# A change to a kernel

A Trainium2 kernel in raw Bass. Each change is traced through the code before it is run; then its result is given, and at the end why.

## The inputs

From the reference program:

~~~python
D_MODEL = 1024
BATCH = 1
SEQ = 1024
DEPTH = 2
GRID_W = 64
CTX_LEN = 256
D_MIX = 1024
HEAD_DIM = 64
EPS = 1e-6
A_GROUPS = 4
A_WIDTH = A_GROUPS * HEAD_DIM
CHUNK = 128
B_HEADS = 8
B_KV_HEADS = 2
B_GROUP = B_HEADS // B_KV_HEADS
B_WIDTH = B_HEADS * HEAD_DIM
B_KV_WIDTH = B_KV_HEADS * HEAD_DIM
Q_BLOCK = 128
ATTN_SCALE = HEAD_DIM ** -0.5
ROPE_THETA = 10000.0
HALF_ROT = HEAD_DIM // 2
ROPE_FREQS = HALF_ROT // 2
C_HEADS = 4
C_WIDTH = C_HEADS * HEAD_DIM
M_CHUNK = 128
F_BIAS_LO = 3.0
F_BIAS_HI = 6.0
SPLIT_SIZES = (A_WIDTH, A_WIDTH, A_WIDTH,
               B_WIDTH, B_KV_WIDTH, B_KV_WIDTH, B_WIDTH,
               C_WIDTH, C_WIDTH, C_WIDTH, C_WIDTH, C_WIDTH, 4 * C_HEADS)
D_IN = 3 * A_WIDTH + 2 * B_WIDTH + 2 * B_KV_WIDTH + 5 * C_WIDTH + 4 * C_HEADS
DEPTH_2 = 1
GLA_HEADS = 4
GLA_DK = 128
GLA_DV = 256
GLA_RANK = 16
GLA_TAU = 16.0
GLA_CHUNK = 64
GLA_QK = GLA_HEADS * GLA_DK
GLA_V = GLA_HEADS * GLA_DV
RET_HEADS = 4
RET_DK = 128
RET_DV = 256
def setup_inputs(seed=0):
    out = dict(first_inputs(seed))
    for name, value in second_inputs(seed + 1).items():
        if name != "x":
            out[name + "_2"] = value
    return out
def setup_inputs(seed=0):
    import zlib
    import numpy as np
    out = dict(_drawn_inputs(seed))
    spreads = {}
    factors = {'b_s': 8.0,
     'g_q': 8.0,
     'g_k': 8.0,
     'g_head': 5.52,
     'b_router_group_2': 3.547,
     'b_router_expert_2': 3.763}
    for name, (base, spread) in spreads.items():
        noise = np.random.default_rng([zlib.crc32(name.encode()), seed]).standard_normal(out[name].shape)
        drawn = base * np.exp(spread * noise) if base else spread * noise
        out[name] = __import__('jax').numpy.asarray(drawn.astype(out[name].dtype))
    for name, factor in factors.items():
        out[name] = (out[name] * factor).astype(out[name].dtype)
    return out
~~~

## The kernel

This version passes the check below. Parts that the changes do not touch are left out, as marked.

~~~python
from contextlib import ExitStack
import itertools
import numpy as np
import concourse.bass as bass
from concourse import mybir
F32 = mybir.dt.float32
I32 = mybir.dt.int32
U32 = mybir.dt.uint32
ALU = mybir.AluOpType
ACT = mybir.ActivationFunctionType
AX = mybir.AxisListType.X
NC_T = 2
NL_T = 8
NT = NC_T + NL_T
T = NT * 128
# ... lines 16 to 25 left out
        self.sem, self.step, self.n, self.at, self.counted = sem, step, 0, {}, False
    def by(self, *key):
        self.n += self.step
        assert self.at.setdefault(key, self.n) == self.n, key
        return self.sem, self.step
    def of(self, *key):
        return self.sem, (self.at[key] if self.counted else self.at.get(key, 1))
# ... lines 33 to 39 left out
    def seq(self, e, ins):
        self.n += 1
        ins.then_inc(self.sem, 1)
        e.wait_ge(self.sem, self.n)
# ... lines 44 to 60 left out
        ins = e.matmul(out, l, r, start=(i == 0), stop=(i == n - 1))
    return ins
def turn(e, pairs, idn):
    for o, i in pairs:
        ins = e.transpose(o, i, idn)
    return ins
def tile(t):
    return slice(t * 128, (t + 1) * 128)
# ... lines 69 to 72 left out
        self.arena, self.at = arena, 0
# ... lines 74 to 85 left out
def lockstep(units):
    units = list(units)
    while units:
        units = [u for u in units if next(u, units) is not units]
def rounds(units):
    units = list(units)
    while units:
        units = [u for u in units if next(u, units) is not units]
# ... lines 94 to 103 left out
class Blocks:
# ... lines 105 to 107 left out
    def order(self):
# ... lines 109 to 116 left out
    before = None
# ... lines 118 to 121 left out
        before = u
    next(before, None)
    next(before, None)
def program(nc, I, out):
    with ExitStack() as ctx:
        arena = ctx.enter_context(nc.sbuf_tensor("arena", [128, ARENA], F32))
# ... lines 128 to 135 left out
        def signal(name, step=1):
# ... lines 137 to 145 left out
        P = [psum[:, i, :] for i in range(8)]
# ... lines 147 to 152 left out
        vo, ao, go = own("vector_step"), own("scalar_step"), own("gpsimd_step")
# ... lines 154 to 163 left out
        ident, ones, sel4, bsel, small = al(128), al(128), al(4, 128), al(128), al(64)
# ... lines 165 to 173 left out
        def ada_later(l):
            return [(0, 4), (0, 5)] + [(1, g) for g in range(6)] if l == 0 else [(2, g) for g in range(12)]
# ... lines 176 to 199 left out
        proj, turned, prod = signal("pe_projected"), signal("pe_turned"), signal("pe_multiplied")
        acop, aexp, arst = signal("a_copied"), signal("a_exponentials"), signal("a_rstd")
        vsta, vcop, vmul = signal("v_statistics"), signal("v_copied"), signal("v_products")
# ... lines 203 to 225 left out
        bcop = signal("a_block_copied")
        bsum = signal("v_block_sums")
        xsum = signal("g_row_sums")
        wsum = signal("v_weight_sums")
        def pe_block(e, f, n, i):
            pair, wk, w, T = f.sets[n]
# ... lines 232 to 274 left out
        def a_block_first(e, f, n):
# ... lines 276 to 278 left out
            e.activation(f.temps[0], P[f.banks[0]][:, 0:f.cols], ACT.Copy).then_inc(*bcop.by(f.key, n, 1))
        def a_block_corner(e, f, n):
            e.wait_ge(*part.of(f.key, n, 2))
            e.activation(f.dst(e, n, 11), P[f.banks[0]][:, 0:f.cols], ACT.Copy).then_inc(*bcop.by(f.key, n, 11))
        def v_blocks(e, f, ns):
            c = f.cols
            c1, u2, u3 = f.temps
            Yb, Zb, Wb = [P[b][:, 0:c] for b in f.banks[1:]]
            for n in ns:
                e.wait_ge(*bcop.of(f.key, n, 1))
                e.wait_ge(*part.of(f.key, n, 6))
                if n:
                    e.wait_ge(*bsum.of(f.key, n - 1, 12))
                e.tensor_tensor(u2, Yb, c1, ALU.add).then_inc(*bsum.by(f.key, n, "u2"))
                yield
                e.wait_ge(*part.of(f.key, n, 7))
                e.tensor_tensor(u3, Yb, c1, ALU.add).then_inc(*bsum.by(f.key, n, "u3"))
                yield
                e.wait_ge(*bsum.of(f.key, n, "u3"))
                e.tensor_tensor(f.dst(e, n, 22), Zb, u3, ALU.add).then_inc(*bsum.by(f.key, n, 22))
                yield
                e.wait_ge(*part.of(f.key, n, 4))
                e.tensor_tensor(f.dst(e, n, 21), Wb, u3, ALU.add).then_inc(*bsum.by(f.key, n, 21))
                yield
                e.wait_ge(*part.of(f.key, n, 3))
                e.tensor_tensor(f.dst(e, n, 12), Zb, u2, ALU.add).then_inc(*bsum.by(f.key, n, 12))
# ... lines 305 to 307 left out
        def v_weight_sums(e, wk, w, T, plain, freed=None):
# ... lines 309 to 313 left out
            e.tensor_tensor(T[0], w[:, lo, R], w[:, lo, L], ALU.subtract).then_inc(*wsum.by(wk, 1))
# ... lines 315 to 318 left out
            e.tensor_tensor(T[1], w[:, hi, R], T[0], ALU.subtract).then_inc(*wsum.by(wk, 2))
# ... lines 320 to 323 left out
            e.tensor_tensor(T[2], w[:, hi, L], T[1], ALU.subtract).then_inc(*wsum.by(wk, 4))
# ... lines 325 to 373 left out
        def a_setup(e):
            e.wait_ge(*cv_in.of(1))
            e.wait_ge(*vmul.of("eps"))
            for i in range(2):
                if i:
                    e.wait_ge(*vmul.of("silu", 0))
                e.activation(ctmp, cvec[:, i], ACT.Exp, scale=-1.0).then_inc(*aexp.by("silu", i))
# ... lines 381 to 396 left out
        def pe_ada(e, n, g, pad, bank):
            w = weight(("ada", n, g), 512)
            e.wait_ge(*w_ready(("ada", n, g)))
            e.wait_ge(*gmul.of("pad", 1 if (n, g) in ((0, 4), (0, 5)) else n))
            for s in range(2):
                for j in range(4):
                    ins = e.matmul(bank[32 * j:32 * j + 32, :], pad_of(pad, 2 * j + s), w[:, 2 * j + s, :],
                                   start=(s == 0), stop=(s == 1))
            ins.then_inc(*proj.by("ada", n, g))
        def v_ada_row(e, n, g, mrow, bank):
            e.wait_ge(*proj.of("ada", n, g))
            if ada_before(n, g):
                e.wait_ge(*turned.of("ada", *ada_before(n, g)))
            e.tensor_copy(mrow, bank.rearrange("p (j c) -> p j c", j=4)).then_inc(*vcop.by("ada", n, g))
        def a_ada_row(e, n, g, mrow, bank):
            e.wait_ge(*proj.of("ada", n, g))
            if ada_before(n, g):
                e.wait_ge(*turned.of("ada", *ada_before(n, g)))
            e.activation(mrow, bank.rearrange("p (j c) -> p j c", j=4), ACT.Copy).then_inc(*acop.by("ada", n, g))
        def pe_ada_turn(e, n, g, mrow, bank, copied):
            e.wait_ge(*copied.of("ada", n, g))
            turn(e, [(bank[:, tile(j)], mrow[:, j, :]) for j in range(4)], ident).then_inc(*turned.by("ada", n, g))
        def v_ada_mod(e, n, g, bank):
            dst = (MODs[0], MODs[1], MOD2)[n]
            e.wait_ge(*turned.of("ada", n, g))
            d_ = dst[:, 4 * g:4 * g + 4, :]
            vo.seq(e, e.tensor_reduce(d_, bank.rearrange("p (a j x) -> p a x j", a=4, j=4)[:, :, 0:2, :], AX, ALU.add))
            e.tensor_tensor(d_, d_, bc(badd[n][:, 4 * g:4 * g + 4], 2), ALU.add).then_inc(*vmul.by("ada", n, g))
        al.at = top
# ... lines 426 to 430 left out
        al.at = keep + 18212
        n_ss = al(NT)
        bc1, bu2, bu3 = al(256), al(256), al(256)
        al.at = keep + 9252
# ... lines 435 to 468 left out
        def v_am(e, l):
            M = mod_of(l)
            e.wait_ge(*vmul.of("ada", l, (3, 5, 11)[l]))
# ... lines 472 to 493 left out
        def a_norm_stats(e, t):
            e.wait_ge(*rows_in[t].of("in", 0))
            ao.seq(e, e.activation(xnT[:, :, tile(t)], Y[:, t, :].rearrange("p (k x) -> p k x", k=8), ACT.Square,
                                   accum_out=n_ss[:, t:t + 1]))
# ... lines 498 to 517 left out
        al.at = keep
# ... lines 519 to 621 left out
        def a_gm(e, l):
# ... lines 623 to 643 left out
            for p in range(1, NT // 2 + 1):
# ... lines 645 to 664 left out
                for t in ts:
                    if t - 2 in tiles_of(l):
                        e.wait_ge(*vmul.of("gmy", l, t - 2))
                    if t >= 2:
                        e.wait_ge(*(bsum.of(f.key, gm_set(t, 1), 21) if t % 2 else bcop.of(f.key, gm_set(t, 1), 11)))
# ... lines 670 to 700 left out
        def v_gm_tile(e, l, t):
            x_ = vu[:, t % 4, :]
            v4 = x_[:, 0:256].rearrange("p (g d) -> p g d", g=4)
            t1, t2, t3, t4, st = t1a[:, t % 2, :], t2a[:, t % 2, :], t3a[:, t % 2, :], t4a[:, t % 2, :], sta[:, t % 2, :]
# ... lines 705 to 707 left out
            else:
                n = gm_set(t, 0)
                e.wait_ge(*bsum.of(("gm", l), n, 22 if t % 2 else 12))
                e.wait_ge(*(bsum.of(("gm", l), n, 21) if t % 2 else bcop.of(("gm", l), n, 11)))
# ... lines 712 to 745 left out
            e.tensor_reduce(st[:, 4:8], q4, AX, ALU.add).then_inc(*vsta.by("gm", l, t))
            yield
            e.wait_ge(*arst.of("gm", l, t))
            e.tensor_tensor(v4, v4, bc(st[:, 4:8], 64), ALU.mult).then_inc(*vmul.by("gmn", l, t))
# ... lines 750 to 767 left out
        def v_gm(e, l):
            f = gm_blocks(l)
            if l == 0:
# ... lines 771 to 774 left out
                e.wait_ge(*turned.of("ada", 0, 3))
            gates, units = [v_weight_sums(e, ("in", l, g), weight(("in", l, g), 512), parts(bT[g]),
# ... lines 777 to 824 left out
        al.at = keep
        KV, kT, qT = al(NT, 256), al(2, T), al(4, T)
# ... lines 827 to 833 left out
        def qk_sets(l):
            m, sets = len(qk_pairs(l)), []
            for j in range(m - 2):
                sets += [("q", j, j), ("z", j, j)]
            sets += [("q", m - 2, m - 2), ("q", m - 1, m - 1), ("z", m - 1, m - 1), ("z", m - 2, m)]
            return sets + [("s", j, m + 1 + j) for j in range(m)]
        def qk_at(l, kind, p):
            j = p - qk_pairs(l)[0]
            return [k[0:2] for k in qk_sets(l)].index((kind, j))
        def qk_last(l, kind):
            return max(n for n, k in enumerate(qk_sets(l)) if k[0] == kind)
        def qk_pair(l, n):
            return qk_pairs(l)[qk_sets(l)[n][1]]
        def k_order(l):
            return qk_pairs(l) + ([] if l == 0 else [0])
        def k_window(l, p):
            i, m = k_order(l).index(p), len(qk_pairs(l))
            return qk_at(l, "q", p) + 1 if i < m - 1 else 2 * m + i - (m - 1)
        def k_before(l, t, step):
            order = [u for p in k_order(l) for u in (2 * p, 2 * p + 1)]
            i = order.index(t) - step
            return order[i] if i >= 0 else None
        def k_slot(l, t):
            return 2 * (k_order(l).index(t // 2) % 2) + t % 2
        def z_before(l, t):
            order = [qk_pair(l, n) for n, k in enumerate(qk_sets(l)) if k[0] == "z"]
            i = order.index(t // 2)
            return 2 * order[i - 1] + t % 2 if i else None
        def in_window(l, n):
            sets, q = qk_sets(l), qk_pairs(l)
            gates = [t for p in q for kind in "zs" if qk_at(l, kind, p) + 1 == n < len(sets) for t in (2 * p + 1, 2 * p)]
            kind = sets[n - 1][0] if gates else None
            return ([p for p in k_order(l) if k_window(l, p) == n], [p for p in q if qk_at(l, "q", p) + 1 == n],
                    [p for p in q if qk_at(l, "q", p) + 2 == n], kind, gates)
        def turns_in(l, n):
            return ([p for p in k_order(l) if k_window(l, p) + 2 == n], [p for p in qk_pairs(l) if qk_at(l, "q", p) + 3 == n])
# ... lines 870 to 883 left out
        def qk_blocks(l):
            sets, m = qk_sets(l), len(qk_pairs(l))
# ... lines 886 to 894 left out
            def first(e, i):
                g, last = ("gm", l), gm_set(NT - 1, 1)
                if i == 1:
                    e.wait_ge(*bcop.of(g, last, 11))
                elif i == 6:
                    e.wait_ge(*bsum.of(g, last, "u3"))
                elif l == 0:
                    e.wait_ge(*(acop if i == 5 else vcop).of("norm", 0, NT - 1))
            def dst(e, n, q):
# ... lines 904 to 909 left out
                if kind == "z":
                    if z_before(l, t) is not None and t // 2 != late_z(l):
# ... lines 912 to 916 left out
            return Blocks(("qk", l), (0, 1, 6, 7), 256,
                          [(gen, ("in", l, GROUP[kind]), weight(("in", l, GROUP[kind]), 512), qk_T(l, kind)) for kind, j, gen in sets],
                          rows, sums, first, dst, (bc1, bu2, bu3))
        def v_qk_weights(e, l, kind):
            if kind == "z":
                e.wait_ge(*gm_freed(l, 1))
            return v_weight_sums(e, ("in", l, GROUP[kind]), weight(("in", l, GROUP[kind]), 512), qk_T(l, kind), None,
                                 (("qk", l), qk_last(l, "z")) if kind == "s" else None)
        def sp_qk(e, l):
# ... lines 926 to 929 left out
            e.dma_start(gqk[:, 1, :], I["g_k"][l].partition_broadcast(128)).then_inc(*qk_in.by("qk", l))
            load_w(e, ("in", l, 3), I["w_in"][3][l], 512, part.of(("qk", l), qk_last(l, "q"), 3))
# ... lines 932 to 951 left out
        def pe_qk_turns(e, l, n):
            for p in turns_in(l, n)[0]:
                for t in (2 * p, 2 * p + 1):
                    e.wait_ge(*vcop.of("kdup", l, t))
                    if k_before(l, t, 2) is not None:
                        e.wait_ge(*acop.of("kT", l, k_before(l, t, 2)))
                    turn(e, [(P[2 + t % 2][:, tile(g)], kds[:, k_slot(l, t), g, :]) for g in range(2)], ident
                         ).then_inc(*turned.by("k", l, t))
            for p in turns_in(l, n)[1]:
                for t in (2 * p, 2 * p + 1):
                    e.wait_ge(*vmul.of("qk", l, t, "q"))
                    if t - 2 in tiles_of(l):
                        e.wait_ge(*acop.of("qT", l, t - 2))
                    turn(e, [(P[4 + t % 2][:, tile(j)], qs[:, t % 4, tile(j)]) for j in range(4)], ident
                         ).then_inc(*turned.by("q", l, t))
        def a_qk_turns(e, l, n):
            for p in turns_in(l, n)[0]:
                for t in (2 * p, 2 * p + 1):
                    e.wait_ge(*turned.of("k", l, t))
                    e.activation(kT[:, :, tile(t)], P[2 + t % 2][:, 0:256].rearrange("p (g t) -> p g t", g=2),
                                 ACT.Copy).then_inc(*acop.by("kT", l, t))
# ... lines 973 to 979 stand in the diff
        def gate_of(l, kind, t):
            if kind == "s" and t in late_gates(l):
                return Y[:, t, 256:768], qk_spare(l)[:, 3072 + 512 * (t % 2):3584 + 512 * (t % 2)]
            return zo(l, t) if kind == "z" else Y[:, t, 256:768], tmg[:, t % 2, :]
        def gate_whole(e, l, kind, t):
            f, n = qk_blocks(l), qk_at(l, kind, t // 2)
            if t % 2:
                e.wait_ge(*bsum.of(f.key, n, 21))
            else:
                e.wait_ge(*bcop.of(f.key, n, 11))
                e.wait_ge(*bsum.of(f.key, n, 12))
        def a_gate(e, l, kind, t):
            x, y = gate_of(l, kind, t)
            gate_whole(e, l, kind, t)
            order = [(k, u) for k, j, gen in qk_sets(l) if k != "q" for u in (2 * qk_pairs(l)[j], 2 * qk_pairs(l)[j] + 1)]
            older = [g for g in order[:order.index((kind, t))] if g[1] % 2 == t % 2]
# ... lines 996 to 1002 left out
        def a_qk(e, l):
            f = qk_blocks(l)
            N = len(f.sets)
            def norm(t, kind):
                st = qk_parts(l, t, kind)[4]
                e.wait_ge(*vsta.of("qk", l, t, kind))
                a_inv_root(e, st, 64).then_inc(*arst.by("qk", l, t, kind))
# ... lines 1010 to 1030 left out
        def g_qk(e, l, first):
            f = qk_blocks(l)
            N = len(f.sets)
            def square(t, kind):
                x_ = qk_parts(l, t, kind)[1]
                if kind == "q":
                    n = qk_at(l, "q", t // 2)
                    if t % 2:
                        e.wait_ge(*bsum.of(f.key, n, 21))
                    else:
                        e.wait_ge(*bcop.of(f.key, n, 11))
                        e.wait_ge(*bsum.of(f.key, n, 12))
                    if t // 2 == qk_pairs(l)[-1]:
                        e.wait_ge(*vmul.of("gate", l, z_before(l, t), "z"))
                    elif t - 2 in tiles_of(l):
                        e.wait_ge(*vmul.of("qk", l, t - 2, "q"))
                elif k_before(l, t, 2) is not None:
                    e.wait_ge(*vmul.of("qk", l, k_before(l, t, 2), "k"))
                e.tensor_tensor(qk_squares(l, t, kind), x_, x_, ALU.mult).then_inc(*gmul.by("sq", l, t, kind))
            def rotate(t, kind):
                n, x_, y_, z_, st = qk_parts(l, t, kind)
# ... lines 1052 to 1057 left out
                e.wait_ge(*qk_in.of("qk", l))
                older = (t - 2 if t - 2 in tiles_of(l) else None) if kind == "q" else k_before(l, t, 2)
                if older is not None:
                    e.wait_ge(*vmul.of("qk", l, older, kind))
# ... lines 1062 to 1065 left out
            for n in range(1, N + 1):
# ... lines 1067 to 1069 left out
                if gen is not None and n > 1:
# ... lines 1071 to 1107 left out
        def v_qk(e, l, sums):
            f = qk_blocks(l)
            N = len(f.sets)
            e.wait_ge(*qk_in.of("qk", l))
            def xyz(t, kind):
                n, x_, y_, z_, st = qk_parts(l, t, kind)
                return x_.rearrange("p (h d) -> p h d", h=n), y_.rearrange("p (h d) -> p h d", h=n), st, n
            def reduced(ts, kind):
                for t in ts:
                    n, y_ = qk_parts(l, t, kind)[0], qk_squares(l, t, kind)
                    e.wait_ge(*gmul.of("sq", l, t, kind))
                    e.tensor_reduce(qk_parts(l, t, kind)[4], y_.rearrange("p (h d) -> p h d", h=n), AX, ALU.add
                                    ).then_inc(*vsta.by("qk", l, t, kind))
            def scaled(ts, kind):
                for t in ts:
                    x3, y3, st, n = xyz(t, kind)
                    e.wait_ge(*arst.of("qk", l, t, kind))
                    e.tensor_tensor(x3, x3, bc(st, 64), ALU.mult).then_inc(*vsta.by("qks", l, t, kind))
            def gained(ts, kind):
                for t in ts:
                    x3, y3, st, n = xyz(t, kind)
                    e.wait_ge(*vsta.of("qks", l, t, kind))
                    ins = e.tensor_tensor(x3, x3, mid(gqk[:, 0 if kind == "q" else 1, :], n), ALU.mult)
                    ins.then_inc(*(vsta.by("qkn", l, t, kind) if t >= NC_T else vmul.by("qk", l, t, kind)))
            def turned_in(ts, kind):
                for t in ts:
                    if t >= NC_T:
                        x3, y3, st, n = xyz(t, kind)
                        e.wait_ge(*vsta.of("qkn", l, t, kind))
                        e.tensor_tensor(y3, x3, mid(rope[:, t - NC_T, 0:64], n), ALU.mult).then_inc(*vsta.by("qky", l, t, kind))
            def added(ts, kind):
                for t in ts:
                    if t >= NC_T:
                        n, x_, y_, z_, st = qk_parts(l, t, kind)
                        e.wait_ge(*vsta.of("qky", l, t, kind))
                        e.wait_ge(*gmul.of("rot", l, t, kind))
                        e.tensor_tensor(x_, y_, z_, ALU.add).then_inc(*vmul.by("qk", l, t, kind))
            def doubled(ts):
                for t in ts:
                    k3 = KV[:, t, 0:128].rearrange("p (g d) -> p g d", g=2)
                    kd4 = kds[:, k_slot(l, t)].rearrange("p g (r d) -> p g r d", r=2)
                    e.wait_ge(*vmul.of("qk", l, t, "k"))
                    if k_before(l, t, 4) is not None:
# ... lines 1151 to 1191 left out
                    v_gate_out(e, l, kind, t)
                if n > 1:
                    next(sums, None)
                next(new, None)
                gained(ta, "q")
                if n == 1:
                    next(sums)
                added(ka, "k")
                doubled(ka)
                for t in gates[1:2]:
                    v_gate_out(e, l, kind, t)
                for _ in new:
                    pass
        al.at = mark
        Pm, PT, sts = al(2, 2 * T), al(7, 512), al(6, 8)
# ... lines 1207 to 1221 stand in the diff
            freed = [done[0]] + ([done[1], late] if l == 0 else [late, done[1]])
            later = ada_later(l)
            for i, a in enumerate(later):
                load_w(e, ("ada",) + a, ada_src(*a), 512, freed[i] if i < 3 else proj.of("ada", *later[i - 3]))
            load_w(e, ("in", l, 4), I["w_in"][4][l], 512, proj.of("ada", *later[-3]))
# ... lines 1227 to 1363 stand in the diff
                    last = vo.did(ins)
                if u in (2, 3):
                    v_gate_log(e, l, "s", late_gates(l)[u - 2])
# ... lines 1367 to 1408 stand in the diff
        dec1, dx, scst, gh = al(2, NT, 2), al(NT, 4), al(2, 16), al(256)
        NMb, mneg, Dm = al(2, 512), al(2, 128), al(2, 512)
        nd, HF, sqb = al(2, 260), al(2, 256), al(256)
        chunk_end = al.at
        LILF, B_, M_ = al(2, T), al(T), al(T)
        graw, gcol, kw = al(2, 256), al(2, 2, 64), al(4, 256)
        gb = gates_b[0:36]
        LI, LF, stack = LILF[0:36, 0, :], LILF[0:36, 1, :], LILF[:, 1, :]
        B, M, NM, Wd = B_[0:36, :], M_[0:36, :], B_[0:36, :], LI
        al.at = chunk_end
        gtr, dg, xr, xo = al(2, 1024), al(2, 4, 128), al(2, 1024), al(2, 1024)
        sso = al(2, NT)
        out_end = al.at
        sqo = dg.rearrange("p q a b -> p (q a b)")
        gf, yab = gtr[:, 1, :], xr[:, 1, 0:768].rearrange("p (k t) -> p k t", k=6)
        dgs = {}
        al.at = top
        yT = al(8, T)
# ... lines 1427 to 1512 left out
        def pe_ml_gates(e, l, t):
# ... lines 1514 to 1518 left out
            turn(e, [(P[6 + i][0:64, tile(j)], gcol[:, i, j, :]) for j in range(2)], ident
                 ).then_inc(*turned.by("mlif", l, t))
            turn(e, [(P[4 + i][:, tile(j)], graw[:, i, tile(j)]) for j in range(2)], ident
                 ).then_inc(*turned.by("mlq", l, t))
        def pe_ml_keys(e, l, p):
# ... lines 1524 to 1529 left out
            turn(e, [(P[4 + p % 2][:, tile(j)], kc(t)[:, j, :]) for j in range(2)], ident).then_inc(*turned.by("mlk", l, t))
        def a_ml(e, l):
# ... lines 1532 to 1547 left out
            for p, t in enumerate(ML4):
                e.wait_ge(*proj.of("ml4", l, t))
                e.activation(kc(t), P[p % 2][:, 0:256].rearrange("p (a b) -> p a b", a=2), ACT.Copy, scale=0.125
# ... lines 1551 to 1553 left out
                if p == 0:
                    e.wait_ge(*vsta.of("lf", l))
                    ao.seq(e, e.activation(B, LF, ACT.Abs))
                    ao.seq(e, e.activation(B, B, ACT.Exp, scale=-1.0))
# ... lines 1558 to 1634 left out
        def pe_gate_cols(e, l):
# ... lines 1636 to 1640 left out
            turn(e, [(cols_bank(c), stack[:, tile(c)]) for c in range(NT)], ident).then_inc(*turned.by("cols", l))
# ... lines 1642 to 1849 left out
        def v_gate_diag(e, l, n):
# ... lines 1851 to 1854 left out
            for q in range(2):
# ... lines 1856 to 1858 left out
                e.tensor_tensor(dg[:, q], mid(ident, 4), bc(cols, 128), ALU.mult).then_inc(*vsta.by("gate_row", l, n, q))
# ... lines 1860 to 1880 left out
        def pe_out(e, l):
# ... lines 1882 to 1940 left out
            turn(e, [(P[4][:, tile(j)], Y[:, ts[0], tile(j)]) for j in range(4)], ident).then_inc(*turned.by("yab", l, 0))
            e.wait_ge(*acop.of("gate_row", l, len(gates_of(l)) - 1, 0))
            turn(e, [(P[2][:, tile(j)], Y[:, ts[0], tile(4 + j)]) for j in range(2)], ident).then_inc(*turned.by("yab", l, 1))
# ... lines 1944 to 1959 left out
            turn(e, [(P[5][:, tile(2 + j)], Y[:, ts[0], tile(6 + j)]) for j in range(2)], ident).then_inc(*turned.by("yc", l))
# ... lines 1961 to 1989 left out
        def a_out(e, l):
# ... lines 1991 to 1997 left out
            def stats(key, t, src, s_):
# ... lines 1999 to 2001 left out
                e.activation(sqo, src, ACT.Square, accum_out=s_).then_inc(*arst.by(key + "s", l, t))
# ... lines 2003 to 2118 left out
        al.at = top
# ... lines 2120 to 2128 left out
        al.at = work
        BF, BB, VT, KT, QT = [0, 0], [0, 0], [0, 0], [0, 0], [0, 0]
# ... lines 2131 to 2162 left out
        def due(g, slots, after=0):
            return [(h, i) for h in range(4) for i, s in enumerate(slots) if SLOTS * h + s + after == g]
        def due_next(g, slots, after=0):
# ... lines 2166 to 2230 left out
        def pe_gla_z(e, h, i):
            d, n = divmod(i, 3)
            a_, b_ = COLS3[n]
# ... lines 2234 to 2261 left out
        def v_gla_decay(e, h, i):
            d, n = divmod(i, 3)
            b_ = (BF, BB)[d][h % 2]
# ... lines 2265 to 2280 left out
        def a_gla_end(e, h, i):
            b_, order = BB[h % 2], back_order()
# ... lines 2283 to 2384 left out
        def a_gla_forth_end(e, h, c):
            b_ = BF[h % 2]
# ... lines 2387 to 2711 left out
        al.at = ret_work
        sgg = al(2, 512)
        zg6 = al(512)
        al.at = ret_work + 3584
        mTg, mSg = al(3, 4, 256), al(4, 4, 128)
        gslot = raw_z + [zg6, arena[:, ret_work + 11320:ret_work + 11832]]
        al.at = ret_work
# ... lines 2719 to 2732 left out
        def merge_blocks(name):
            every_set = merge_sets(name)
            T, S = (mTg, mSg) if name == "bg" else (mTr, mSr)
# ... lines 2736 to 2822 left out
        def a_merge(e, name):
            f, tmp = merge_blocks(name), sgg if name == "bg" else sgr
            N, last = len(f.sets), merge_at(name, name, 1, 0)
# ... lines 2826 to 2869 left out
        def v_merge(e, name):
            f, tmp = merge_blocks(name), sgg if name == "bg" else sgr
            T = mTg if name == "bg" else mTr
            N, last = len(f.sets), merge_at(name, name, 1, 0)
# ... lines 2874 to 2948 left out
        al.at = ret_work
# ... lines 2950 to 3195 left out
        def v_ret_back(e, h, n):
            order = back_order()
# ... lines 3198 to 3362 left out
        al.at = ret_work
        al.at = ret_work + 1024
# ... lines 3365 to 3539 left out
        al.at = ret_work
        nx, fr, Xi, Fi, xst, rq, xe, vx, wf, zero, FX = [al(32) for _ in range(11)]
        pj, bs, gs, tmp, cb, cx = al(10, 16), al(2, 36), al(3, 32), al(16, 32), al(16, 15), al(32, 14)
        slT, cmp = al(128), al(32, 32)
        assert al.at <= ret_work + 4096
        al.at = ret_work + 4104
# ... lines 3546 to 3551 left out
        al.at = late + 512
        em, em2, OH, MS, lgT, foldl = al(8, 32), al(8, 32), al(2, 8, 32), al(8, 32), al(128), al(36)
        assert al.at <= ret_work + 8192
        al.at = ret_work
# ... lines 3556 to 3594 left out
        def a_route(e):
# ... lines 3596 to 3603 left out
            row = pj[:, 8, :]
# ... lines 3605 to 3644 left out
        def v_route(e):
# ... lines 3646 to 3657 left out
            r_, e_, x_, b_, q_, s_, g_, d_, row, z_ = [pj[:, n, :] for n in range(10)]
# ... lines 3659 to 3672 left out
            e.tensor_tensor(row, row, z_, ALU.subtract).then_inc(*vsta.by("row"))
# ... lines 3674 to 3823 left out
        def a_turn(e, n):
# ... lines 3825 to 3827 left out
            for j in range(4):
                ins = e.activation(xb[n % 2][:, j, :], P[0][:, tile(j)], ACT.Identity, bias=MOD2[:, 24 + j, 0:1],
                                   scale=AF[:, j:j + 1])
# ... lines 3831 to 4079 left out
def _constants():
# ... lines 4081 to 4098 left out
    row, col = (tok // 64).astype(np.float32), (tok % 64).astype(np.float32)
# ... lines 4100 to 4199 left out
~~~

## The check

Each version is built for the chip and then run in the instruction-level simulator with its race detector on. The run must end, and the outputs must be finite and agree with the reference within bounds. A version can fail by a data race, a semaphore race, a deadlock, NaN or inf, wrong values, a read of memory that it has not written, or a refusal by the build. The simulator fills memory that was never written with NaN and refuses most reads of bytes that still belong to an earlier tile.

## Change 1, to the kernel above

~~~diff
--- before.py
+++ after.py
@@ -973,7 +973,7 @@
             for p in turns_in(l, n)[1]:
                 for t in (2 * p, 2 * p + 1):
                     e.wait_ge(*turned.of("q", l, t))
-                    e.activation(qT[:, :, tile(t)], P[4 + t % 2].rearrange("p (g t) -> p g t", g=4), ACT.Copy
+                    e.activation(qT[:, :, tile(t)], P[4 + t % 2].rearrange("p (g t) -> p g t", g=4), ACT.Copy, scale=-0.125
                                  ).then_inc(*acop.by("qT", l, t))
         def late_gates(l):
             return [2 * qk_pairs(l)[-1] + i for i in (1, 0)]
@@ -1207,15 +1207,14 @@
         mrow1, Of, pad1 = KV[:, 0:4, 0:128], KV[:, 4:8, 0:128], KV[:, 8:10, 0:128]
         att2 = sel4[:, 0, :].rearrange("p (r d) -> p r d", r=2)
         S5 = psum[:, 0:5, :].rearrange("p b n -> p (b n)")
+        P_ON_V = (1, 2)
         def att_units(l):
             return [(t, h) for t in tiles_of(l) for h in range(0, 8, 2)]
         def att_tiles(l, u):
             return NC_T if att_units(l)[u][0] < NC_T else NT
-        def ada_steps(l, u):
+        def ada_step(l, u):
             ng, step, at = (8, 4, 2) if l == 0 else (12, 2, 4)
-            mul = (u - at) // step if u >= at and (u - at) % step == 0 and (u - at) // step < ng else None
-            tr = (u - at - 1) // step if u > at and (u - at - 1) % step == 0 and (u - at - 1) // step < ng else None
-            return mul, tr
+            return (u - at) // step if u >= at and (u - at) % step == 0 and (u - at) // step < ng else None
         def sp_att(e, l):
             done = [part.of(("qk", l), qk_last(l, kind), 3) for kind in "zs"]
             late = vmul.of("gate", l, late_gates(l)[1], "s")
@@ -1227,137 +1226,152 @@
             load_w(e, ("in", l, 6), I["w_in"][6][l], 272, proj.of("ada", *later[-2]))
             load_w(e, ("out", l, 0), I["w_out"][l][0], 512, proj.of("ada", *later[-1]))
         def copied_P(l, u, g):
-            return (vcop if g in (2, 3) else acop).of("PT", l, u, g)
+            return (vcop if g in P_ON_V else acop).of("PT", l, u, g)
         def PT_of(l, u, g):
             return PT[:, (sum(att_tiles(l, i) // 2 for i in range(u)) + g) % 7, :]
         def att_scores(l, u, r):
             if att_tiles(l, u) == NT:
                 return S5[:, r * T:(r + 1) * T]
-            return P[3 * r][:, 0:NC_T * 128]
+            return P[3 * r + u % 2][:, 0:NC_T * 128]
         def score_parts(l, u):
             if att_tiles(l, u) < NT:
                 return [(0, 0, 256), (1, 0, 256)]
             return [(0, 1024, 1280), (1, 256, 768), (0, 0, 512), (1, 768, 1280), (0, 512, 1024), (1, 0, 256)]
+        def att_ring(l):
+            units, order = att_units(l), []
+            for u in range(len(units) + 2):
+                v, w = u - 1, u - 2
+                mul = ada_step(l, u)
+                ng = att_tiles(l, v) // 2 if 0 <= v < len(units) else 0
+                order += [("P", v, g) for g in range(min(3, ng))]
+                if 0 <= w < len(units):
+                    order.append(("values", w))
+                if mul is not None:
+                    order.append(("row", mul))
+                order += [("P", v, g) for g in range(3, ng)]
+                if 0 <= w < len(units):
+                    order.append(("out", w))
+                if mul is not None:
+                    order.append(("mod", mul))
+            return order
+        def att_bank(l, *user):
+            return P[5 + att_ring(l).index(user) % 3]
+        def ring_read(l, user):
+            kind = user[0]
+            if kind == "values":
+                return acop.of("values", l, user[1])
+            if kind == "row":
+                return acop.of("ada", *ada_later(l)[user[1]])
+            if kind == "P":
+                return copied_P(l, *user[1:])
+            if kind == "out":
+                return vmul.of("att", l, user[1])
+            return vmul.of("ada", *ada_later(l)[user[1]])
         def pe_att(e, l):
-            units = att_units(l)
-            bank_free = [None, None]
-            def take(i):
-                if bank_free[i]:
-                    e.wait_ge(*bank_free[i])
-            def turn_P(u, g):
-                take(g % 2)
+            units, ring = att_units(l), att_ring(l)
+            def take(*user):
+                i = ring.index(user)
+                if i >= 3:
+                    e.wait_ge(*ring_read(l, ring[i - 3]))
+                return P[5 + i % 3]
+            def scores(u):
+                t, h = units[u]
                 n = att_tiles(l, u) * 128
-                turn(e, [(P[5 + g % 2][:, tile(2 * j + r)], Pm[:, u % 2, r * n + (2 * g + j) * 128:r * n + (2 * g + j + 1) * 128])
-                         for j in range(2) for r in range(2)], ident).then_inc(*turned.by("P", l, u, g))
-                bank_free[g % 2] = copied_P(l, u, g)
-            def values(u, gs):
-                t, h = units[u]
-                ng = att_tiles(l, u) // 2
-                for g in gs:
-                    if g >= ng:
-                        continue
-                    e.wait_ge(*copied_P(l, u, g))
-                    if g == 0 and ada_free:
-                        e.wait_ge(*ada_free.pop())
-                    elif g == 0 and u:
-                        e.wait_ge(*acop.of("values", l, u - 1))
+                if u == 0:
+                    last = len(qk_sets(l)) - 1
+                    e.wait_ge(*bcop.of(("qk", l), last, 11))
+                    e.wait_ge(*bsum.of(("qk", l), last, "u3"))
+                    e.wait_ge(*acop.of("qT", l, NT - 1))
+                    e.wait_ge(*acop.of("kT", l, 2 * k_order(l)[-1] + 1))
+                elif n == T:
+                    e.wait_ge(*aexp.of("att", l, u - 1, 0))
+                elif u >= 2:
+                    e.wait_ge(*aexp.of("att", l, u - 2, 0))
+                for r, a_, b_ in score_parts(l, u):
+                    if (r, a_, n) == (1, 0, T):
+                        e.wait_ge(*prod.of("scores", l, u, 0, T))
+                    ins = e.matmul(att_scores(l, u, r)[:, a_:b_], qT[64 * r:64 * r + 64, h // 2, tile(t)],
+                                   kT[64 * r:64 * r + 64, h // 4, a_:b_], start=True, stop=True)
+                    if (r, b_) in ((0, T), (0, 1024), (1, 256), (1, 768), (1, T)) or n < T:
+                        ins.then_inc(*prod.by("scores", l, u, r, b_))
+            def values(w):
+                t, h = units[w]
+                b, ng = take("values", w), att_tiles(l, w) // 2
+                for g in range(ng):
+                    e.wait_ge(*copied_P(l, w, g))
                     for j in range(2):
-                        ins = e.matmul(P[7][64 * j:64 * j + 64, 0:256],
+                        ins = e.matmul(b[64 * j:64 * j + 64, 0:256],
                                        KV[:, 2 * g + j, 128 + 64 * (h // 4):192 + 64 * (h // 4)],
-                                       PT_of(l, u, g)[:, 256 * j:256 * j + 256], start=(g == 0), stop=(g == ng - 1))
-                    if g == ng - 1:
-                        ins.then_inc(*prod.by("values", l, u))
-            ada_free = []
-            def turn_values(u):
-                e.wait_ge(*acop.of("values", l, u))
-                take(1)
-                turn(e, [(P[6][:, tile(r)], Of[:, 2 * (u % 2) + r, :]) for r in range(2)], ident).then_inc(*turned.by("values", l, u))
-                bank_free[1] = vmul.of("att", l, u)
-            for u in range(len(units) + 3):
+                                       PT_of(l, w, g)[:, 256 * j:256 * j + 256], start=(g == 0), stop=(g == ng - 1))
+                ins.then_inc(*prod.by("values", l, w))
+            def turn_P(v, g):
+                b, n = take("P", v, g), att_tiles(l, v) * 128
+                turn(e, [(b[:, tile(2 * j + r)], Pm[:, v % 2, r * n + (2 * g + j) * 128:r * n + (2 * g + j + 1) * 128])
+                         for j in range(2) for r in range(2)], ident).then_inc(*turned.by("P", l, v, g))
+            def turn_values(w):
+                b = take("out", w)
+                e.wait_ge(*acop.of("values", l, w))
+                turn(e, [(b[:, tile(r)], Of[:, 2 * (w % 2) + r, :]) for r in range(2)], ident).then_inc(*turned.by("values", l, w))
+            for u in range(len(units) + 2):
+                v, w, mul = u - 1, u - 2, ada_step(l, u)
                 if u < len(units):
-                    t, h = units[u]
-                    n = att_tiles(l, u) * 128
-                    if u:
-                        e.wait_ge(*aexp.of("att", l, u - 1, 0))
-                    else:
-                        last = len(qk_sets(l)) - 1
-                        e.wait_ge(*bcop.of(("qk", l), last, 11))
-                        e.wait_ge(*bsum.of(("qk", l), last, "u3"))
-                        e.wait_ge(*acop.of("qT", l, NT - 1))
-                        e.wait_ge(*acop.of("kT", l, 2 * k_order(l)[-1] + 1))
-                    for r, a_, b_ in score_parts(l, u):
-                        if (r, a_, n) == (1, 0, T):
-                            e.wait_ge(*prod.of("scores", l, u, 0, T))
-                        ins = e.matmul(att_scores(l, u, r)[:, a_:b_], qT[64 * r:64 * r + 64, h // 2, tile(t)],
-                                       kT[64 * r:64 * r + 64, h // 4, a_:b_], start=True, stop=True)
-                        if (r, b_) in ((0, T), (0, n - 256), (1, 256), (1, T)) or n < T:
-                            ins.then_inc(*prod.by("scores", l, u, r, b_))
+                    scores(u)
                 if u == 0:
                     for who in ("v", "a", "g"):
                         e.wait_ge(*met[who].of(("qk", l)))
-                v, w = u - 1, u - 2
                 ng = att_tiles(l, v) // 2 if 0 <= v < len(units) else 0
                 if ng:
                     e.wait_ge(*aexp.of("att", l, v, 0))
-                for gs, ws in (((0, 1), (0, 1, 2)), ((2, 3), (3, 4))):
-                    for g in gs:
-                        if g < ng:
-                            turn_P(v, g)
-                    if 0 <= w < len(units):
-                        values(w, ws)
-                if ng > 4:
-                    turn_P(v, 4)
-                if w >= 1:
-                    turn_values(w - 1)
-                mul, tr = ada_steps(l, u)
+                for g in range(min(3, ng)):
+                    turn_P(v, g)
+                if 0 <= w < len(units):
+                    values(w)
                 if mul is not None:
-                    e.wait_ge(*acop.of("values", l, w))
-                    pe_ada(e, *ada_later(l)[mul], pad1, P[7])
-                    ada_free.append(acop.of("ada", *ada_later(l)[mul]))
-                if tr is not None:
-                    e.wait_ge(*acop.of("values", l, w))
-                    pe_ada_turn(e, *ada_later(l)[tr], mrow1, P[7], acop)
-                    ada_free.append(vmul.of("ada", *ada_later(l)[tr]))
+                    pe_ada(e, *ada_later(l)[mul], pad1, take("row", mul))
+                for g in range(3, ng):
+                    turn_P(v, g)
+                if 0 <= w < len(units):
+                    turn_values(w)
+                if mul is not None:
+                    pe_ada_turn(e, *ada_later(l)[mul], mrow1, take("mod", mul), acop)
         def v_att(e, l):
             units, last = att_units(l), None
-            for u in range(len(units) + 3):
+            for u in range(len(units) + 2):
                 if u < len(units):
                     st = sts[:, u % 6, :]
                     if att_tiles(l, u) == NT:
+                        e.wait_ge(*prod.of("scores", l, u, 1, 768))
+                        e.tensor_reduce(st[:, 3:4], S5[:, 1536:2048], AX, ALU.min)
                         e.wait_ge(*prod.of("scores", l, u, 1, T))
-                        vo.seq(e, e.tensor_reduce(st[:, 3:4], S5[:, 1536:2560], AX, ALU.max))
+                        e.tensor_reduce(st[:, 6:7], S5[:, 2048:2560], AX, ALU.min)
+                        e.wait_ge(*prod.of("scores", l, u, 1, 256))
                         e.wait_ge(*prod.of("scores", l, u, 0, 1024))
-                        e.wait_ge(*prod.of("scores", l, u, 1, 256))
-                        vo.seq(e, e.tensor_reduce(st[:, 0:2], P[2].rearrange("p (r n) -> p r n", r=2), AX, ALU.max))
+                        vo.seq(e, e.tensor_reduce(st[:, 0:2], P[2].rearrange("p (r n) -> p r n", r=2), AX, ALU.min))
+                        e.tensor_scalar(st[:, 3:4], st[:, 3:4], st[:, 6:7], st[:, 1:2], ALU.min, ALU.min
+                                        ).then_inc(*vsta.by("att", l, u, 1))
+                        vo.seq(e, e.tensor_reduce(st[:, 2:3], S5[:, 0:1024], AX, ALU.min))
+                        e.tensor_scalar(st[:, 2:3], st[:, 2:3], st[:, 0:1], None, ALU.min).then_inc(*vsta.by("att", l, u, 0))
+                    else:
                         for r in (1, 0):
-                            if r == 0:
-                                vo.seq(e, e.tensor_reduce(st[:, 2:3], S5[:, 0:1024], AX, ALU.max))
-                            e.tensor_scalar(st[:, 2 + r:3 + r], st[:, 2 + r:3 + r], st[:, r:r + 1], -0.125, ALU.max, ALU.mult
-                                            ).then_inc(*vsta.by("att", l, u, r))
-                    else:
-                        e.wait_ge(*prod.of("scores", l, u, 0, 256))
-                        e.wait_ge(*prod.of("scores", l, u, 1, 256))
-                        for r in (1, 0):
-                            vo.seq(e, e.tensor_reduce(st[:, 2 + r:3 + r], att_scores(l, u, r), AX, ALU.max))
-                            e.tensor_scalar(st[:, 2 + r:3 + r], st[:, 2 + r:3 + r], -0.125, None, ALU.mult
-                                            ).then_inc(*vsta.by("att", l, u, r))
-                v = u - 1
+                            e.wait_ge(*prod.of("scores", l, u, r, 256))
+                            e.tensor_reduce(st[:, 2 + r:3 + r], att_scores(l, u, r), AX, ALU.min).then_inc(*vsta.by("att", l, u, r))
+                v, w, mul = u - 1, u - 2, ada_step(l, u)
                 if 0 <= v < len(units):
-                    for g in range(2, min(4, att_tiles(l, v) // 2)):
-                        e.wait_ge(*turned.of("P", l, v, g))
-                        e.tensor_copy(PT_of(l, v, g), P[5 + g % 2]).then_inc(*vcop.by("PT", l, v, g))
-                x = u - 3
-                if x >= 0:
-                    t, h = units[x]
-                    st = sts[:, x % 6, :]
-                    e.wait_ge(*aexp.of("att", l, x, 0))
+                    for g in P_ON_V:
+                        if g < att_tiles(l, v) // 2:
+                            e.wait_ge(*turned.of("P", l, v, g))
+                            e.tensor_copy(PT_of(l, v, g), att_bank(l, "P", v, g)).then_inc(*vcop.by("PT", l, v, g))
+                if w >= 0:
+                    t, h = units[w]
+                    st = sts[:, w % 6, :]
+                    e.wait_ge(*aexp.of("att", l, w, 0))
                     vo.seq(e, e.reciprocal(st[:, 6:8], st[:, 4:6]))
-                    e.wait_ge(*turned.of("values", l, x))
+                    e.wait_ge(*turned.of("values", l, w))
                     if last:
                         e.wait_ge(*last)
-                    y4 = P[6][:, 0:256].rearrange("p (r k d) -> p r k d", r=2, k=2)
-                    e.tensor_reduce(att2, y4.rearrange("p r k d -> p r d k"), AX, ALU.add).then_inc(*vmul.by("att", l, x))
-                    e.wait_ge(*vmul.of("att", l, x))
+                    y4 = att_bank(l, "out", w)[:, 0:256].rearrange("p (r k d) -> p r k d", r=2, k=2)
+                    e.tensor_reduce(att2, y4.rearrange("p r k d -> p r d k"), AX, ALU.add).then_inc(*vmul.by("att", l, w))
+                    e.wait_ge(*vmul.of("att", l, w))
                     for r in range(2):
                         yv = Y[:, t, 256 + 64 * (h + r):320 + 64 * (h + r)]
                         ins = e.scalar_tensor_tensor(yv, att2[:, r, :], st[:, 6 + r:7 + r], yv, ALU.mult, ALU.mult)
@@ -1367,42 +1381,41 @@
                 elif u == 4:
                     for t in late_gates(l):
                         v_gate_out(e, l, "s", t)
-                mul, tr = ada_steps(l, u)
-                if tr is not None:
-                    v_ada_mod(e, *ada_later(l)[tr], P[7])
+                if mul is not None:
+                    v_ada_mod(e, *ada_later(l)[mul], att_bank(l, "mod", mul))
         def a_att(e, l):
             units = att_units(l)
             for u in range(len(units) + 2):
-                v, w = u - 1, u - 2
-                if 0 <= v < len(units):
-                    for g in range(min(2, att_tiles(l, v) // 2)):
-                        e.wait_ge(*turned.of("P", l, v, g))
-                        e.activation(PT_of(l, v, g), P[5 + g % 2], ACT.Copy).then_inc(*acop.by("PT", l, v, g))
-                if u < len(units):
-                    n, st = att_tiles(l, u) * 128, sts[:, u % 6, :]
-                    if u > 1:
-                        e.wait_ge(*turned.of("P", l, u - 2, att_tiles(l, u - 2) // 2 - 1))
-                    for r in (1, 0):
+                v, w, mul = u - 1, u - 2, ada_step(l, u)
+                groups = [g for g in range(att_tiles(l, v) // 2) if g not in P_ON_V] if 0 <= v < len(units) else []
+                for g in groups[0:1]:
+                    e.wait_ge(*turned.of("P", l, v, g))
+                    e.activation(PT_of(l, v, g), att_bank(l, "P", v, g), ACT.Copy).then_inc(*acop.by("PT", l, v, g))
+                for r in (1, 0):
+                    if u < len(units):
+                        n, st = att_tiles(l, u) * 128, sts[:, u % 6, :]
+                        if u > 1 and r:
+                            e.wait_ge(*turned.of("P", l, u - 2, att_tiles(l, u - 2) // 2 - 1))
                         e.wait_ge(*vsta.of("att", l, u, r))
                         e.activation(Pm[:, u % 2, r * n:(r + 1) * n], att_scores(l, u, r), ACT.Exp, bias=st[:, 2 + r:3 + r],
-                                     scale=0.125, accum_out=st[:, 4 + r:5 + r]).then_inc(*aexp.by("att", l, u, r))
+                                     scale=-1.0, accum_out=st[:, 4 + r:5 + r]).then_inc(*aexp.by("att", l, u, r))
                 if w >= 0:
                     e.wait_ge(*prod.of("values", l, w))
                     if w > 1:
                         e.wait_ge(*turned.of("values", l, w - 2))
-                    e.activation(Of[:, 2 * (w % 2):2 * (w % 2) + 2, :], P[7][:, 0:256].rearrange("p (r q) -> p r q", r=2), ACT.Copy
+                    e.activation(Of[:, 2 * (w % 2):2 * (w % 2) + 2, :],
+                                 att_bank(l, "values", w)[:, 0:256].rearrange("p (r q) -> p r q", r=2), ACT.Copy
                                  ).then_inc(*acop.by("values", l, w))
-                if 0 <= v < len(units) and att_tiles(l, v) // 2 > 4:
-                    e.wait_ge(*turned.of("P", l, v, 4))
-                    e.activation(PT_of(l, v, 4), P[5], ACT.Copy).then_inc(*acop.by("PT", l, v, 4))
+                if mul is not None:
+                    a_ada_row(e, *ada_later(l)[mul], mrow1, att_bank(l, "row", mul))
+                for g in groups[1:]:
+                    e.wait_ge(*turned.of("P", l, v, g))
+                    e.activation(PT_of(l, v, g), att_bank(l, "P", v, g), ACT.Copy).then_inc(*acop.by("PT", l, v, g))
                 if u in (1, 2):
                     a_gate(e, l, "s", late_gates(l)[u - 1])
                 elif u == 3:
                     for t in late_gates(l):
                         a_gate_exp(e, l, "s", t)
-                mul = ada_steps(l, u)[0]
-                if mul is not None:
-                    a_ada_row(e, *ada_later(l)[mul], mrow1, P[7])
         al.at = keep
         qT2, Cst = al(2, T), al(2, NT, 130)
         colA, colM, colW = al(NT, 4, 4), al(NT, 2, 4), al(NT, 2, 4)
~~~

### Trace

1. Diff, in order.
   - `a_qk_turns`: the `qT` copy gains `scale=-0.125`.
   - Names: `P_ON_V = (1, 2)` is new, and `ada_step` gives one index instead of two. `copied_P` now says `vcop` for g 1 and 2, and short units score in banks 3r + u % 2.
   - `att_ring`, `att_bank` and `ring_read` rotate banks 5, 6, 7 over users P, values, row, out, mod.
   - `pe_att`: new `take`, `scores` waits and order of work. The loop ends one trip sooner.
   - `v_att`: max becomes min, reductions are split, `st[:, 6:7]` is scratch, P groups 1 and 2 are copied, and the output stage moves from u-3 to u-2.
   - `a_att`: group 0 first, then exponentials with `scale=-1.0`, values, ada row, groups 3 and 4.
   - Context left as it was: `al(7, 512)` for `PT`, and `PT_of` with `% 7`.

2. Arithmetic of the sign. Is the softmax the same? `qT` holds -0.125 q, so a score is s' = -0.125 q.k. The bias is min(s') = -max(0.125 q.k), and `ACT.Exp` with `scale=-1.0` forms exp(0.125 q.k - max). That equals the old expression. `Copy` with a float scale is already used by `kc(t)` with 0.125, so the form is legal, and the power of two costs no precision.

3. Long-unit statistics. T = 1280, so r = 1 starts at column 1280. `S5[:, 1536:2048]` is bank 3, r = 1 columns 256 to 768, guarded by `prod.of("scores", l, u, 1, 768)`. `S5[:, 2048:2560]` is bank 4, guarded by (1, T). Bank 2 holds r = 0 from 1024 and r = 1 below 256; the last part, (1, 256), guards it, and both row tiles there are kept apart by the wait on (0, T). Banks 0 and 1 are guarded by (0, 1024). All five keys are incremented in `scores`.
   The first two reductions carry no increment, but `vo.seq` on the third waits for its completion and VectorE is a strict FIFO, so `tensor_scalar` reads settled `st` values. Its two pointer scalars are both fp32. After `vsta` r = 1, ScalarE reads banks 2 to 4 while VectorE reads banks 0 and 1: no shared bank.

4. Short units. u = 0 uses banks 0 and 3, u = 1 banks 1 and 4, u = 2 returns to 0 and 3 after `aexp.of("att", l, u - 2, 0)`. The r = 0 exponential is the later of the pair, so both banks are free. Assuming `tiles_of(0)` rises from 0 (its line is left out), unit 8 is the first long one and waits for `aexp` of unit 7. `st` slots u % 6 are also free by then, since VectorE waited on `aexp` of the older unit before its reciprocal.

5. Ring of banks. In a long step without ada the users are P0 P1 P2 V P3 P4 O. `take` makes V wait for P0's copy, P3 for P1's, P4 for P2's, O for V's. In the next step P0, P1 and P2 wait for P3, P4 and O. With ada the order is P0 P1 P2 V R P3 P4 O M, and R waits for P1, P3 for P2, P4 for V, O for R, M for P3. `pe_att` issues in the same order as `att_ring` lists. Every earlier occupant of a bank is thus read before PE writes it again.

6. Can these waits form a cycle? At step u ScalarE does P0, exp(u), values(w), row, P3, P4, while VectorE does the reductions of u, P1, P2, out(w), mod. PE's scores(u) come first and need only exp(u-1). P0 through V then need work of step u-1 or the first ScalarE copy; R needs P1, which VectorE reaches after scores(u); O needs values and R on ScalarE; M needs the row. No wait points at something behind it. Ada counts fit: l = 0 at u = 2, 6, ..., 30 gives 8; l = 1 at 4, 6, ..., 26 gives 12.

7. `PT` slots. P2 is now turned before values(w), so who frees the slot it is copied into? A long unit has 5 groups. If unit w begins at index B, its groups hold B to B+4, and unit v = w+1 holds B+5 to B+9. With seven slots, (v, g) lands on index B+g-2:
   - g = 0 and 1 fall on the unit before w's last two, or on what they replace there (indices B-2, B-1). Those were read by values(w-1) or, where unit w-1 is short, also by the values of the unit before it, in earlier steps, and PE's turn follows them. Safe.
   - g = 2 falls on B, which is (w, 0).
   - g = 3 and 4 fall on (w, 1) and (w, 2).

8. Real numbers at l = 0, step u = 10, v = 9, w = 8. Eight short units take indices 0 to 7, unit 8 takes 8 to 12, unit 9 takes 13 to 17. (9, 2) is 15 % 7 = 1 and (8, 0) is 8 % 7 = 1. PE issues `for g in range(min(3, ng)): turn_P(v, g)`, so g = 2 raises `turned.by("P", l, 9, 2)`, and only afterwards `values(8)`, whose g = 0 matmuls stream `PT_of(l, 8, 0)`.
   VectorE runs `e.wait_ge(*turned.of("P", l, v, g))` then `e.tensor_copy(PT_of(l, v, g), ...)`. That wait is met before values(8) begins. Nothing else in VectorE's stream before the copy comes from values(8): the step's reductions wait for scores(10), issued earlier still, and the previous step ended with out(7). So the write to slot 1 and PE's read of slot 1 have no order.

9. Does any wait on the PE side order them the other way? values(8) waits on `copied_P(l, 8, g)` and, through `take`, on P(9, 0)'s `acop`. It does not wait on `vcop` of (9, 2), and if it did it would read unit 9's data. The old order was turns 0 and 1, values of groups 0 to 2, then turns 2 and 3. Since PE matmuls complete in program order, `turned` for g = 2 then implied that slot had been read. The change moves the turn ahead of that read. Groups 3 and 4 keep the protection, as their turns still follow all of values(w).

10. Remaining places. The `Pm` rewrite waits for the last turn of unit u-2; `Of` rewrites wait for `turned` values of w-2; `att2` is guarded by `last`. After layer 0 the last ring users, indices 262 and 263, sit in banks 6 and 7. The waits that open the following phase are left out and are not judged.

11. Weighing. The sign change, bank ring, statistics and wait graph all hold. The fault is the write-after-read on `PT`: (v, 2) against (v-1, 0), unordered in every pair of consecutive long units, first at step u = 10 of layer 0. It does not depend on the schedule, since no semaphore chain joins the two. Wrong attention values could follow, but the race detector should meet the two accesses first. The forecast is a data race in SBUF between VectorE's `tensor_copy` and the values matmul.

Verdict before the run: it fails with a data race (chance of passing: 4 in 100).

### Result

The version failed with a data race.

~~~text
RaceCondition: Single-core race (core 0)
WRITE(arena) without proper synchronization with prior op READ(arena) which is PE instruction #1059, but this WRITE is only synchronized with PE instructions through #1058.
Prior Instruction I-1674 :  PE Matmult wait:S[a_copied]>=54 out=[dt.float32@psum_set+2560:[[4096, 64], [1, 256]]] in=[dt.float32@arena_set+50000:[[53200, 128], [1, 256]], dt.float32@arena_set+34256:[[53200, 128], [1, 64]]] start_tensor_calc=True stop_tensor_calc=False tile_size=(128, 64) tile_position=(0, 0) 
Current Instruction I-20133 : DVE TensorCopy wait:S[pe_turned]>=70 out=[dt.float32@arena_set+50000:[[53200, 128], [1, 512]]] in=[dt.float32@psum_set+3584:[[4096, 128], [1, 512]]]  update:S[v_copied]++1
~~~

## Trying a fix

Step 8 found it: offset 50000 is slot 1, I-20133 copies (9, 2) from bank 7, and I-1674 is PE #1059, values(8)'s first matmul. VectorE must wait for values(v-1) before copying group 2; `arena` likely lacks 512 columns for an eighth slot.

~~~diff
--- before.py
+++ after.py
@@ -1361,4 +1361,6 @@
                         if g < att_tiles(l, v) // 2:
                             e.wait_ge(*turned.of("P", l, v, g))
+                            if g == 2 and v > 0:
+                                e.wait_ge(*prod.of("values", l, v - 1))
                             e.tensor_copy(PT_of(l, v, g), att_bank(l, "P", v, g)).then_inc(*vcop.by("PT", l, v, g))
                 if w >= 0:
~~~

The last matmul of values(v-1) raises the awaited count, so its reads of the slot precede the copy. No cycle follows: values(v-1) needs copies of unit v-1 and ScalarE's copy of (v, 0), and VectorE has already copied (v, 1). Groups 3 and 4 stay behind ScalarE's own wait for values. No space or increment is added. The left-out waits of the next phase, with the new last ring users, remain the main risk. Chance of passing: 77 in 100.

The patched version passed the check.

The run confirms that the wait on `prod.of("values", l, v - 1)` removes the race; a chip did not run it. The patch cures the fault and gives up the overlap of the group 2 copy with those matmuls. "must wait for values(v-1)" asks for more than the fault needs: only its group 0 matmuls read that slot, and turning group 2 after them, with `att_ring` changed to match, would also order the copy. "offset 50000 is slot 1" and the lack of columns rest on the left-out layout.

## Why change 1 failed

A semaphore orders an overwrite only after reads that precede its increment. `turned` for group 2 used to follow the slot's old read; now it precedes it, and program order on PE no longer helps. By the Trainium skill's architecture page, engines run independently and unsynchronized access is a hazard, so a run on the chip could read wrong values too (not run).

The trace in hindsight. Steps 7 to 9 decided it. The message names no units: step u = 10 puts the copy in bank 7 and the values in bank 5, but step u = 11 does as well, so the exact pair stays likely. Step 6's "need only exp(u-1)" fits long units after unit 0; by `scores`, a short unit from u = 2 on waits for exp(u-2), and unit 0 waits on the phase before, which adds no cycle. Step 4 assumed the order of `tiles_of(0)`, and step 10 left the following phase unjudged; the passing run found no fault there. The patched version keeps the sign change, statistics and bank ring, and adds one edge to the wait graph, so the simulator accepts those; the chip was not run.

To carry over. When an engine's work is reordered around a rotating buffer, compute for each slot which older read the new write replaces, and check that some wait in front of that write, directly or through a chain of waits, implies that the read is over.
